# A change to a kernel

A Trainium2 kernel in raw Bass. Each change is traced through the code before it is run; then its result is given, and at the end why.

## The inputs

From the reference program:

~~~python
D_MODEL = 1024
BATCH = 1
SEQ = 1024
DEPTH = 2
CHUNK = 64
HEAD_DIM = 64
MIX_WIDTH = D_MODEL
H_A = 4
BAND_A = 9
REL_CLIP = 128
H_B = 4
KV_B = 2
WINDOW_B = 128
BAND_B = WINDOW_B // CHUNK
H_C = 4
DQK_C = HEAD_DIM // 2
DV_C = HEAD_DIM
H_D = 4
H_IDX = 4
D_IDX = 32
TOPK_MAX = 256
Q_BLOCK = 128
D_FF = 4 * D_MODEL
ROPE_THETA = 10000.0
LN_EPS = 1e-5
DEEPNORM_ALPHA = (2 * DEPTH) ** 0.25
DEEPNORM_BETA = (8 * DEPTH) ** -0.25
IN_SIZES = (
    H_A * HEAD_DIM, H_A * HEAD_DIM, H_A * HEAD_DIM,
    H_B * HEAD_DIM, KV_B * HEAD_DIM, KV_B * HEAD_DIM,
    H_C * 2 * DQK_C, H_C * 2 * DQK_C, H_C * DV_C,
    H_D * HEAD_DIM, HEAD_DIM, HEAD_DIM,
    H_IDX * D_IDX, D_IDX, H_IDX,
)
P_IN = sum(IN_SIZES)
kernel_name = "hybrid_chunk_causal_headgroups"
_drawn_inputs = setup_inputs
def setup_inputs(seed: int = 0) -> dict:
    key = jax.random.key(seed)
    ks = jax.random.split(key, 11)
    f32 = jnp.float32
    return {
        "x": jax.random.normal(ks[0], (BATCH, SEQ, D_MODEL), f32),
        "w_in": jax.random.normal(ks[1], (DEPTH, D_MODEL, P_IN), f32) * D_MODEL ** -0.5,
        "rel_bias": jax.random.normal(ks[2], (DEPTH, H_A, 2 * REL_CLIP + 1), f32) * 0.1,
        "sinks": jax.random.normal(ks[3], (DEPTH, H_B), f32) * 0.5,
        "diff_lambda": jax.random.normal(ks[4], (DEPTH, 4, DQK_C), f32) * 0.1,
        "diff_subln_g": 1.0 + 0.02 * jax.random.normal(ks[5], (DEPTH, DV_C), f32),
        "w_out": jax.random.normal(ks[6], (DEPTH, MIX_WIDTH, D_MODEL), f32) * (MIX_WIDTH ** -0.5 * DEEPNORM_BETA),
        "ln_g": 1.0 + 0.02 * jax.random.normal(ks[7], (DEPTH, 2, D_MODEL), f32),
        "ln_b": 0.02 * jax.random.normal(ks[8], (DEPTH, 2, D_MODEL), f32),
        "w_up": jax.random.normal(ks[9], (DEPTH, D_MODEL, D_FF), f32) * D_MODEL ** -0.5,
        "w_down": jax.random.normal(ks[10], (DEPTH, D_FF, D_MODEL), f32) * (D_FF ** -0.5 * DEEPNORM_BETA),
    }
def setup_inputs(seed=0):
    import zlib
    import numpy as np
    out = dict(_drawn_inputs(seed))
    spreads = {}
    factors = {'rel_bias': 32.944, 'sinks': 8.0, 'diff_lambda': 6.775, 'diff_subln_g': 8.0}
    for name, (base, spread) in spreads.items():
        noise = np.random.default_rng([zlib.crc32(name.encode()), seed]).standard_normal(out[name].shape)
        drawn = base * np.exp(spread * noise) if base else spread * noise
        out[name] = __import__('jax').numpy.asarray(drawn.astype(out[name].dtype))
    for name, factor in factors.items():
        out[name] = (out[name] * factor).astype(out[name].dtype)
    return out
~~~

## The kernel

This version passes the check below. Parts that the changes do not touch are left out, as marked.

~~~python
from contextlib import ExitStack
import numpy as np
import concourse.bass as bass
from concourse import mybir
F32 = mybir.dt.float32
F32R = mybir.dt.float32r
BF16 = mybir.dt.bfloat16
I32 = mybir.dt.int32
U8 = mybir.dt.uint8
ALU = mybir.AluOpType
ACT = mybir.ActivationFunctionType
AX_X = mybir.AxisListType.X
D_MODEL, SEQ, DEPTH, CHUNK, HD = 1024, 1024, 2, 64, 64
P = 128
TILES = SEQ // P
KT = D_MODEL // P
H = 4
# ... lines 18 to 20 left out
H_IDX, D_IDX = 4, 32
DQK_C = 32
LN_EPS = 1e-5
ALPHA = (2 * DEPTH) ** 0.25
BIG = 1e30
W = 512
BLK = 256
A_Q, A_K, A_V = 0, 256, 512
B_Q, B_K, B_V = 768, 1024, 1152
C_Q, C_K, C_V = 1280, 1536, 1792
D_Q, D_K, D_V = 2048, 2304, 2368
I_Q, P_IN = 2432, 2596
N_ABC, N_D, N_I = D_Q, I_Q - D_Q, P_IN - I_Q
GROUPS = [(I_Q, P_IN), (D_Q, I_Q)] + [(W * j, W * j + W) for j in (2, 3, 1, 0)]
RING = 4
# ... lines 36 to 39 left out
B_W = 2 * P
FF_CHUNKS = D_FF // W
FIRST_SEL = TOPK // P
SEL = list(range(FIRST_SEL, TILES))
SEL_N = [P * (i + 1) for i in SEL]
SEL_AT = [sum(SEL_N[:j]) for j in range(len(SEL))]
NSEL = len(SEL)
BY_DVE, BY_ACT = [4, 3, 1], [5, 2, 0]
COL = {j: c for c, j in enumerate(BY_DVE + BY_ACT)}
# ... lines 49 to 96 left out
RELEASE = _plan_releases()
HEADS = [(kind, h) for kind in "CABD" for h in range(H)]
DV = HD
JOBS = [(hd, m) for hd in range(len(HEADS)) for m in range(2 if HEADS[hd][0] == "C" else 1)]
C_JOBS = 2 * H
SCALE = {"A": HD ** -0.5, "B": HD ** -0.5, "C": DQK_C ** -0.5, "D": HD ** -0.5}
SLOT = [0, 1, 0, 1] + [2, 0, 1] * 4
# ... lines 104 to 118 left out
    for job, (hd, _) in enumerate(JOBS):
        kind = HEADS[hd][0]
# ... lines 121 to 125 left out
STEPS = list(_steps())
N_STEPS = len(STEPS)
FIRST_STEP = [min(n for n, z in enumerate(STEPS) if z[0] == j) for j in range(len(JOBS))] + [N_STEPS]
HALF_END = [n for n, z in enumerate(STEPS) if z[6]]
HALF_OF = {n: m for m, n in enumerate(HALF_END)}
LAG, TURN_LAG = 2, 5
LAST_STEPS = TURN_LAG + 1
def first_key(kind, i):
    return {"A": max(0, i - BAND_T + 1), "B": max(0, i - 1)}.get(kind, 0)
def pieces(job):
    kind = HEADS[JOBS[job][0]][0]
    for i in range(TILES):
# ... lines 138 to 141 left out
        if cut <= i:
            yield i, 1 if k0 < cut else 0, cut, i + 1
PIECES = [list(pieces(j)) for j in range(len(JOBS))]
PIECE_BASE = [sum(len(z) for z in PIECES[:j]) for j in range(len(JOBS) + 1)]
def at_step(n):
    if n >= N_STEPS:
# ... lines 148 to 177 stand in the diff
        S = {n: ctx.enter_context(nc.semaphore(n)) for n in sem_names}
        w_loaded = [ctx.enter_context(nc.semaphore(f"w_loaded{j}")) for j in range(RAW_RING)]
        stacked = [ctx.enter_context(nc.semaphore(f"stacked{j}")) for j in range(3)]
        const_loaded = ctx.enter_context(nc.semaphore("const_loaded"))
# ... lines 182 to 187 left out
        def tensor(name, shape, dtype, offset=None):
            size = int(np.prod(shape[1:])) * mybir.dt.size(dtype)
            return nc.alloc_sbuf_tensor_at(name, [P] + list(shape[1:]), dtype,
                                           offset=region(size) if offset is None else offset)
# ... lines 192 to 195 left out
        raw_i = tensor("raw_i", [P, TILES, N_I], F32, X0 + score_bytes)
        compared = tensor("compared", [P, 2, SEQ], U8)
        R1 = region(8 * D_MODEL * TILES)
        xhi = tensor("xhi", [P, KT, SEQ], F32R, R1)
# ... lines 200 to 207 stand in the diff
        r += 8 * H * P + 6 * P
        oe = [tensor(f"oe{j}", [P, W], F32, r + 4 * W * j) for j in range(2)]
        r += 8 * W
        mT = tensor("mT", [P, P], F32R, r)
# ... lines 212 to 216 left out
        R2 = region(4 * TILES * (N_ABC + N_D + 11))
        row = [BLK, BLK, V_ROW, BLK, BLK + 2, BLK, BLK, V_ROW]
        place = [R2 + 4 * TILES * sum(row[:b]) for b in range(9)]
        raw01 = tensor("raw01", [P, 2, TILES, BLK], F32, R2)
        raw = [raw01[:, 0], raw01[:, 1]] + [tensor(f"raw{b}", [P, TILES, row[b]], F32, place[b]) for b in range(2, 8)]
        v_a, v_c = (raw[b][:].rearrange("p t (h d) -> p t h d", d=HD + 1) for b in (2, 7))
# ... lines 223 to 228 stand in the diff
        ik = tensor("ik", [P, SEQ], F32R, R2 + 4 * SEQ * (4 + H_IDX))
        mhi = tensor("mhi", [P, KT, SEQ], F32R, R2)
        mlo = tensor("mlo", [P, KT, SEQ], F32R, R2 + 4 * KT * SEQ)
        hhi = [tensor(f"hhi{j}", [P, 4, SEQ], F32R, R2 + 32 * SEQ * j) for j in range(2)]
        hlo = [tensor(f"hlo{j}", [P, 4, SEQ], F32R, R2 + 32 * SEQ * j + 16 * SEQ) for j in range(2)]
        gain = tensor("gain", [P, D_MODEL], F32, R2 + 4 * TILES * N_ABC)
# ... lines 235 to 237 left out
        wlo = [tensor(f"wlo{j}", [P, W], F32R) for j in range(RING)]
        V0 = region(16 * SEQ)
        rot1 = tensor("rot1", [P, SEQ], F32, V0)
        rot2 = tensor("rot2", [P, SEQ], F32, V0 + 4 * SEQ)
        relu_i = [tensor(f"relu_i{j}", [P, SEQ], F32, V0 + 4 * SEQ * (2 + j)) for j in range(2)]
        hidden = [tensor(f"hidden{j}", [P, W], F32, V0 + 4 * W * j) for j in range(4)]
# ... lines 244 to 256 stand in the diff
        bias_lo = tensor("bias_lo", [P, H, 2 * P], F32R, R1 + blk_bytes + 8 * H * P)
        selmask = tensor("selmask", [P, 2 * sum(SEL_N)], BF16, X0)
        signs = tensor("signs", [P, 2, SEQ], BF16, X0 + score_bytes + 8 * SEQ)
        const_raw = tensor("const_raw", [P, 5 * P], F32, V0)
        ident_r = tensor("ident_r", [P, P], F32R)
        ident = ident_r[:].bitcast(F32)
        ident_bf = tensor("ident_bf", [P, P], BF16)
        cs64 = tensor("cs64", [P, 2, TILES, 32], F32)
        cs32 = tensor("cs32", [P, 2, TILES, 16], F32)
# ... lines 266 to 271 stand in the diff
        lam4 = tensor("lam4", [P, 4, DQK_C], F32, V0 + 8 * SEQ)
        lam0 = tensor("lam0", [P, 2], F32)
        subln = tensor("subln", [P, DV], F32)
        ldot = tensor("ldot", [P, 2], F32)
# ... lines 276 to 279 left out
        count = tensor("count", [P, NSEL], F32)
# ... lines 281 to 286 left out
        flip = tensor("flip", [P, NSEL], I32)
# ... lines 288 to 302 left out
        ps = ctx.enter_context(nc.psum_tensor("ps", [P, 8, W], F32))
        def block(c0, n, t0=0, nt=TILES):
            return raw[c0 // BLK][:, t0:t0 + nt, c0 % BLK:c0 % BLK + n]
        first = ctx.enter_context(ExitStack())
        blk = first.enter_context(nc.Block())
        @blk.sync
        def _(sp):
            sp.dma_start(const_raw[:, 0:P], ident_in).then_inc(const_loaded, 16)
            sp.dma_start(const_raw[:, P:5 * P], bmask_in).then_inc(const_loaded, 16)
            sp.dma_start(cs64[:], cs64_in).then_inc(const_loaded, 16)
            sp.dma_start(cs32[:], cs32_in).then_inc(const_loaded, 16)
            sp.dma_start(selc[:], selc_in).then_inc(const_loaded, 16)
            for t in range(TILES):
                sp.dma_start(x[:, t, :], x_in[0, P * t:P * t + P, :]).then_inc(x_first[t], 16)
            sp.wait_ge(const_loaded, 80)
# ... lines 318 to 358 left out
        def _(sp):
# ... lines 360 to 364 left out
            def stack(hd):
                kind, h = HEADS[hd]
                tiles, earlier = stacks[SLOT[hd]], slot_before(hd)
                sp.wait_ge(S["qk_lo"], 4 * (hd // 2 + 1))
                if earlier is not None:
# ... lines 370 to 387 stand in the diff
                                 ).then_inc(stacked[SLOT[hd]], 16)
            for n in range(N_SLABS):
                if n == STACK_SLAB:
                    for hd in range(len(HEADS)):
                        stack(hd)
                if n >= RAW_RING:
                    sp.wait_ge(S["w_lo"], n - RAW_RING + 1)
                src, k, a, b = slab_source(n)
                sp.dma_start(wraw[n % RAW_RING][:, 0:b - a],
                             src[bass.ds(layer, 1), P * k:P * k + P, a:b].rearrange("a p n -> (a p) n")
# ... lines 398 to 424 stand in the diff
                if n >= RING:
                    done, value = RELEASE[n - RING]
                    pool.wait_ge(S[done], value)
                if n in BY_SCALAR:
                    pool.wait_ge(S["w_hi_act"], BY_SCALAR.index(n) + 1)
# ... lines 430 to 433 left out
                nc.gpsimd.tensor_tensor(wlo[j][:, 0:w], loaded, whi[j][:, 0:w].bitcast(F32),
                                        ALU.subtract).then_inc(S["w_lo"], 1)
        @blk.tensor
        def _(pe):
# ... lines 438 to 471 left out
            turn_stream(of_x, 0, before=lambda t: pe.wait_ge(x_first[t], 16))
            pe.wait_ge(S["t_lo"], 16)
            def project(part):
                g, half = PARTS[part]
                def free(bank):
                    if half == 0:
                        pe.wait_ge(S["p_out"], bank + 1)
                    elif half == 1:
                        pe.wait_ge(S["p_out"], 8 + bank - 4 + 1)
                    elif g == 2:
                        pe.wait_ge(S["i_relu"], NSEL * H_IDX)
                    elif g > 2:
                        pe.wait_ge(S["p_out"], 8 * (g - 1) + bank + 1)
                a, b = GROUPS[g]
                tiles, bank0 = (range(TILES), 0) if half is None else (range(4 * half, 4 * half + 4), 4)
# ... lines 487 to 490 left out
            pe.wait_ge(S["p_out"], 4)
# ... lines 492 to 499 left out
            pe.wait_ge(S["p_out"], 16)
            pe.wait_ge(S["ik_lo"], 4)
            pe.wait_ge(S["i_stacked"], 16 * 3 * (H_IDX + 1))
            for v in range(NSEL * H_IDX):
# ... lines 504 to 507 left out
                for c in range(0, n, W):
                    e = min(n, c + W)
                    last = mm(ps[:, bank + c // W, 0:e - c], iq[h][0:3 * D_IDX, P * i:P * i + P],
                              ik[0:3 * D_IDX, c:e], start=True, stop=True)
# ... lines 512 to 527 stand in the diff
                    last = nc.tensor.transpose(ps[:, 4, P * t:P * t + P], src, ident)
                last.then_inc(S["qk_ready"], 1)
            def score(job, p):
                hd, m = JOBS[job]
                kind, h = HEADS[hd]
                i, _, ka, kb = PIECES[job][p]
# ... lines 534 to 543 stand in the diff
                if kind == "C":
                    q, k = tiles[2 * m:2 * m + 2]
                    last = mm(o, q[0:3 * DQK_C, at_q], k[0:3 * DQK_C, at_k], start=True, stop=not masked)
                else:
                    mm(o, tiles[0][:, at_q], tiles[1][:, at_k], start=True, stop=False)
                    last = mm(o, tiles[2][0:96, at_q], tiles[3][0:96, at_k], start=False, stop=not masked)
                if masked:
                    n = P * (kb - ka)
                    last = mm(o[:, n - CHUNK:n], first_half, minus_big[:], start=False, stop=True)
# ... lines 553 to 561 stand in the diff
                hd, m = JOBS[job]
                kind, h = HEADS[hd]
                if n == FIRST_STEP[job]:
                    pe.wait_ge(S["m_row"], 16 * (job + 1))
                    if kind == "A":
                        pe.wait_ge(S["bias_t_ready"], 1)
                    if kind == "D":
                        pe.wait_ge(S["masks_ready"], NSEL)
# ... lines 570 to 573 left out
                tiles = stacks[SLOT[hd]]
# ... lines 575 to 606 left out
            def pv(n):
                job, kt, a, b, half, fresh, end = STEPS[n]
                kind, h = HEADS[JOBS[job][0]]
                turn = 2 * job + half
                pe.wait_ge(S["p_done"], n + 1)
                if turn >= 2:
                    pe.wait_ge(S["o_evac"], turn - 1)
                mm(ps[0:HD + 1, 5 + turn % 2, P * (a - 4 * half):P * (b - 4 * half)], values(kind, h, kt),
# ... lines 615 to 624 stand in the diff
            pe.wait_ge(S["roped"], 1)
            for j in range(4):
                turn_qk(0, j)
            for p in range(len(PIECES[0])):
# ... lines 629 to 643 left out
            pe.wait_ge(S["mix_done"], 1)
            turn_stream(of_mix, 16)
            pe.wait_ge(S["t_lo"], 32)
            for half in range(2):
                for k in range(KT):
                    for g in range(2):
# ... lines 650 to 652 left out
                        for b in range(4):
                            t, bank = 4 * half + b, 4 * g + b
                            if k == 0 and half:
                                pe.wait_ge(S["o_sum"], bank + 1)
                            hi, lo = mhi[:, k, P * t:P * t + P], mlo[:, k, P * t:P * t + P]
# ... lines 658 to 660 left out
                            if k == KT - 1:
                                last.then_inc(S["o_ready"], 1)
                        if k < KT - 1:
                            last.then_inc(S["w_used"], 1)
            pe.wait_ge(S["o_sum"], 12)
            turn_stream(of_x, 32, range(4), lambda t: pe.wait_ge(S["ln_done"], t + 1))
            pe.wait_ge(S["o_sum"], 16)
# ... lines 668 to 709 left out
            def down_by_tokens(c):
                pe.wait_ge(S["u_lo"], 8 * (c + 1))
                for half in range(2):
                    for f in range(4):
                        for col in range(2):
# ... lines 715 to 717 left out
                            for b in range(4):
# ... lines 719 to 721 left out
                                hi, lo = (z[c % 2][:, f, P * t:P * t + P] for z in (hhi, hlo))
# ... lines 723 to 738 left out
        def _(act):
# ... lines 740 to 746 left out
            def weights_hi(slabs):
                for n in slabs:
                    done, value = RELEASE[n - RING]
# ... lines 750 to 755 left out
            def take_projection(g, tiles=range(TILES)):
                a, b = GROUPS[g]
                for t in tiles:
# ... lines 759 to 777 left out
                    last.then_inc(S["p_out"], 1)
# ... lines 779 to 788 left out
            for j in range(4):
                n, dst = (P, iq_parts[0]) if j < 2 else (D_IDX, ik_parts[0])
# ... lines 791 to 795 left out
            for h in range(H_IDX + 1):
                act.wait_ge(S["ik_lo"], 2 if h < H_IDX else 4)
                for j, part in enumerate((0, 1, 0) if h < H_IDX else (0, 0, 1)):
                    dst, src, row = (iq[h], iq_parts[part], D_IDX * h) if h < H_IDX else (ik, ik_parts[part], 0)
# ... lines 800 to 811 left out
            for bit in range(31):
                act.wait_ge(S["k_candidate"], bit + 1)
                for m, j in enumerate(BY_ACT):
# ... lines 815 to 817 left out
                    nc.scalar.activation(signs[:, (3 * bit + m) % 2, 0:n],
                                         scores[:, SEL_AT[j]:SEL_AT[j] + n], ACT.Sign,
                                         bias=cand[:, c:c + 1].bitcast(F32),
                                         accum_out=count[:, c:c + 1]).then_inc(S["k_counted"], 1)
                if bit + 1 in TAKE_AFTER:
                    take_projection(TAKE_AFTER[bit + 1])
            for g in range(2 + len(TAKE_AFTER), len(GROUPS)):
                take_projection(g)
            act.dma_start(bias_a[:], of_layer(bias_in).rearrange("h p n -> p h n")
                          ).then_inc(S["bias_loaded"], 16)
            act.dma_start(bias_raw[:], of_layer(bias_t_in).rearrange("h p n -> p h n")
# ... lines 829 to 838 stand in the diff
                kind, h = HEADS[hd]
                act.wait_ge(S["m_turned"], job + 1)
                if job:
                    act.wait_ge(S["m_row"], 16 * job)
                nc.scalar.activation(mT[0:TILES, :], ps[0:TILES, 4, 0:P], ACT.Copy).then_inc(S["m_copied"], 1)
                if kind == "B":
                    if h >= 2:
                        act.wait_ge(S["o_out"], 2 * job - 2)
                    nc.scalar.activation(es[:, h % 2, :], mr[:, job % 2, :].bitcast(F32), ACT.Exp, bias=sinks[:, h:h + 1],
                                         scale=SCALE["B"]).then_inc(S["es_ready"], 1)
                act.wait_ge(S["m_copied"], job + 1)
                row = stacks[SLOT[hd]][2 * m if kind == "C" else 2][96:97, :]
                act.dma_start(row.bitcast(F32), mT[0:TILES, :].bitcast(F32)).then_inc(S["m_row"], 16)
            def exponent(n):
# ... lines 853 to 856 left out
                nc.scalar.activation(probT[n % 4][:, 0:P * (b - a)], ps[:, 2 + n % 2, 0:P * (b - a)], ACT.Exp,
                                     scale=SCALE[HEADS[JOBS[job][0]][0]]).then_inc(S["p_done"], 1)
            def evacuate(turn):
                act.wait_ge(S["pv_done"], HALF_END[turn] + 1)
                if turn >= 2:
                    act.wait_ge(S["o_turned"], turn - 1)
                nc.scalar.activation(oe[turn % 2][0:65, :], ps[0:65, 5 + turn % 2, :], ACT.Copy).then_inc(S["o_evac"], 1)
# ... lines 864 to 875 left out
            def load_norm(j):
                for dst, src in ((gain, ln_g), (shift, ln_b)):
                    act.dma_start(dst[:], of_layer(src)[j:j + 1, :].partition_broadcast(P).rearrange(
                        "p a d -> p (a d)")).then_inc(S["gb_loaded"], 16)
            act.wait_ge(S["mix_done"], 1)
            act.dma_start(x[:], resid.rearrange("(t p) d -> p t d", p=P)).then_inc(S["x_loaded"], 16)
# ... lines 882 to 885 left out
            def relu(n):
                act.wait_ge(S["u_ready"], n + 1)
# ... lines 888 to 890 left out
                nc.scalar.activation(hidden[n % 4][:], ps[:, 2 * f + half, :], ACT.Relu).then_inc(S["u_relu"], 1)
# ... lines 892 to 914 left out
        def _(dve):
            v_ = nc.vector
            steps = [0]
            def then(ins):
                steps[0] += 1
                ins.then_inc(S["chain"], 1)
                dve.wait_ge(S["chain"], steps[0])
# ... lines 922 to 933 left out
            def split_lo(dst, hi, base, groups=range(16)):
                for n in groups:
                    t, c = divmod(n, 2)
                    dve.wait_ge(S["t_hi"], base + n + 1)
                    at_ = (slice(None), slice(4 * c, 4 * c + 4), slice(P * t, P * t + P))
                    v_.tensor_tensor(dst[at_], ps[:, turn_bank(base + n), :].rearrange("p (j q) -> p j q", j=4),
                                     hi[at_].bitcast(F32), ALU.subtract).then_inc(S["t_lo"], 1)
            def rope(v, heads, cs, half, t0, nt, scratch):
                v = v.rearrange("p t (h s d) -> p t h s d", s=2, d=half)
                a, b = v[:, :, :, 0, :], v[:, :, :, 1, :]
                shape = (P, nt, heads, half)
                cos, sin = (cs[:, j, t0:t0 + nt, :].unsqueeze(2).broadcast_to(shape) for j in range(2))
                n = nt * heads * half
                u, w = (z[:, 0:n].rearrange("p (t h d) -> p t h d", t=nt, h=heads) for z in scratch)
                v_.tensor_tensor(u, b, sin, ALU.mult)
                then(v_.tensor_tensor(w, a, sin, ALU.mult))
                v_.tensor_tensor(a, a, cos, ALU.mult)
                then(v_.tensor_tensor(b, b, cos, ALU.mult))
                v_.tensor_tensor(a, a, u, ALU.subtract)
                then(v_.tensor_tensor(b, b, w, ALU.add))
            split_lo(xlo, xhi, 0)
            dve.wait_ge(S["misc_loaded"], 64)
            for j in range(2):
                then(v_.tensor_tensor_reduce(out=ldum[:], in0=lam4[:, 2 * j, :], in1=lam4[:, 2 * j + 1, :],
                                             scale=1.0, scalar=0.0, op0=ALU.mult, op1=ALU.add,
# ... lines 959 to 969 left out
            for j in range(4):
                n, (hi, lo) = (P, iq_parts) if j < 2 else (D_IDX, ik_parts)
                at_ = (slice(0, n), slice(W * (j % 2), W * (j % 2) + W))
# ... lines 973 to 975 left out
            for v in range(NSEL * H_IDX):
# ... lines 977 to 981 left out
                if h == 0:
                    ins = v_.tensor_scalar(acc, r_, wi[:, i, 0:1], None, ALU.mult)
                else:
                    ins = v_.scalar_tensor_tensor(out=acc, in0=r_, scalar=wi[:, i, h:h + 1], in1=acc,
# ... lines 986 to 991 left out
            for j in range(NSEL):
                ins = v_.memset(scores[0:CHUNK, SEL_AT[j] + SEL_N[j] - CHUNK:SEL_AT[j] + SEL_N[j]], -3e38)
# ... lines 994 to 1010 left out
            for j in COL:
                ins = v_.tensor_scalar(seg(j), seg(j), sgn[:, COL[j]:COL[j] + 1], None, ALU.mult)
# ... lines 1013 to 1035 left out
            for j in COL:
                ins = v_.tensor_scalar(seg(j), seg(j), sgn[:, COL[j]:COL[j] + 1], None, ALU.mult)
            then(ins)
            dve.wait_ge(S["p_out"], 8 * 4)
            for c0 in (C_Q, C_K):
                rope(block(c0, BLK), 8, cs32, 16, 0, TILES, (rot1, rot2))
            v_.memset(flip[:], 0).then_inc(S["roped"], 1)
            def above():
                for j in COL:
                    then(compare(j, thr[:, COL[j]:COL[j] + 1], ALU.is_gt, count2))
                then(v_.tensor_scalar(count2[:], count2[:], -1.0, float(TOPK), ALU.mult, ALU.add))
            def select(j):
                n, c = SEL_N[j], COL[j]
                eq, run = late1[:, 0:n], late2[:, 0:n]
                then(v_.tensor_scalar(eq, seg(j), thr[:, c:c + 1], None, ALU.is_equal))
                then(v_.tensor_tensor_scan(run, eq, eq, 0.0, ALU.add, ALU.max))
                then(v_.scalar_tensor_tensor(out=eq, in0=run, scalar=count2[:, c:c + 1], in1=eq,
                                             op0=ALU.is_le, op1=ALU.mult))
                then(v_.scalar_tensor_tensor(out=eq, in0=seg(j), scalar=thr[:, c:c + 1], in1=eq,
                                             op0=ALU.is_gt, op1=ALU.add))
                mask = selmask[:, 2 * SEL_AT[j]:2 * SEL_AT[j] + n]
                v_.tensor_scalar(mask, eq, -1.0, BIG, ALU.add, ALU.mult).then_inc(S["masks_ready"], 1)
                dve.wait_ge(S["masks_ready"], j + 1)
# ... lines 1059 to 1061 left out
            def turn_bias():
# ... lines 1063 to 1067 left out
                v_.tensor_tensor(bias_lo[:], bias_raw[:], bias_hi[:].bitcast(F32), ALU.subtract
                                 ).then_inc(S["bias_t_ready"], 1)
            def largest(job, p):
                hd, m = JOBS[job]
                kind, h = HEADS[hd]
                i, c, ka, kb = PIECES[job][p]
                s_, n = PIECE_BASE[job] + p, P * (kb - ka)
                dve.wait_ge(S["s_ready"], s_ + 1)
                if s_ >= 2:
                    dve.wait_ge(S["s_max"], s_ - 1)
                if kind == "C" or (kind == "D" and i < FIRST_SEL):
                    add = zero[:, 0:1].broadcast_to((P, n))
                elif kind == "A":
                    add = bias_a[:, h, 2 * P - n:2 * P] if kb == i + 1 else farmask[:, 3 * P - n:3 * P]
                elif kind == "B":
                    add = bmask[:, B_W - n:B_W]
                else:
# ... lines 1085 to 1091 stand in the diff
                kind = HEADS[JOBS[job][0]][0]
                first = min([i for i, c, _, _ in PIECES[job] if c == 1], default=TILES)
                dve.wait_ge(S["s_max"], PIECE_BASE[job + 1])
                a, b = nm[:, job % 2, 0, :], nm[:, job % 2, 1, :]
                if first < TILES:
                    then(v_.tensor_tensor(a[:, first:TILES], a[:, first:TILES], b[:, first:TILES], ALU.min))
                v_.tensor_scalar(mr[:, job % 2, :], a, 1.0 / SCALE[kind], None, ALU.mult).then_inc(S["m_ready"], 1)
            def take_output(turn):
                job, half = divmod(turn, 2)
# ... lines 1101 to 1107 stand in the diff
                    then(v_.tensor_tensor(total, o[:, :, HD:65], es[:, h % 2, 4 * half:4 * half + 4].unsqueeze(2), ALU.add))
                    then(v_.reciprocal(rinv[:], rinv[:]))
                else:
                    then(v_.reciprocal(total, o[:, :, HD:65]))
                if m:
                    then(v_.tensor_scalar(rinv[:], rinv[:], nlam[:, 0:1], None, ALU.mult))
                at_ = mix[:, "ABCD".index(kind), 4 * half:4 * half + 4, HD * h:HD * h + HD]
                dst = other[:] if m else at_
                v_.tensor_tensor(dst, o[:, :, 0:HD], total.broadcast_to((P, 4, HD)), ALU.mult).then_inc(S["o_out"], 1)
                if m:
                    dve.wait_ge(S["o_out"], turn + 1)
# ... lines 1119 to 1124 left out
            def norm_c(t0):
                o = mix[:, 2, t0:t0 + 4, :].rearrange("p t (h d) -> p t h d", d=HD)
                shape = (P, 4, H, HD)
                sc = rs1[:, 4 * t0:4 * t0 + 16].rearrange("p (t h) -> p t h", t=4).unsqueeze(3)
                then(v_.tensor_tensor(o, o, sc.broadcast_to(shape), ALU.mult))
# ... lines 1130 to 1136 stand in the diff
                hd, m = JOBS[job]
                kind, h = HEADS[hd]
                if job == 0:
                    dve.wait_ge(S["bias_loaded"], 16)
                    then(v_.tensor_copy(far[:].unsqueeze(2), bias_a[:, :, 0:1]))
                if job in (1, 2):
                    scale_bias(2 * (job - 1))
                    scale_bias(2 * (job - 1) + 1)
                if job == 3:
                    dve.wait_ge(S["bias_t_loaded"], 16)
# ... lines 1147 to 1178 stand in the diff
                largest(0, p)
            row_max(0)
            for n in range(N_STEPS + LAST_STEPS):
                for p in pieces_at(n):
                    largest(at_step(n)[0] + 1, p)
                if pair_turn_at(n):
# ... lines 1185 to 1193 stand in the diff
            split_lo(mlo, mhi, 16)
            dve.wait_ge(S["x_loaded"], 16)
            def statistics(t, col):
                v_.bn_stats(bn[:, t, col, :], x[:, t, W * col:W * col + W]).then_inc(S["halves"], 1)
            def sum_out(half):
                for n in range(8 * half, 8 * half + 8):
                    g, t = n // 4 % 2, 4 * half + n % 4
                    dve.wait_ge(S["o_ready"], n + 1)
                    xs = x[:, t, W * g:W * g + W]
                    v_.scalar_tensor_tensor(out=xs, in0=xs, scalar=ALPHA, in1=ps[:, n % 8, :],
                                            op0=ALU.mult, op1=ALU.add).then_inc(S["o_sum"], 1)
                    if n > 8 * half:
                        dve.wait_ge(S["o_sum"], n)
                        statistics(4 * half + (n - 1) % 4, (n - 1) // 4 % 2)
                dve.wait_ge(S["o_sum"], 8 * half + 8)
                statistics(4 * half + 3, 1)
            def norm(t0, halves):
                dve.wait_ge(S["halves"], halves)
                for t in range(t0, t0 + 4):
                    ins = v_.bn_aggr(mv[:, t, :], bn[:, t, :, :])
# ... lines 1214 to 1216 left out
                for t in range(t0, t0 + 4):
# ... lines 1218 to 1220 left out
                    v_.scalar_tensor_tensor(out=xs, in0=xs, scalar=rs1[:, t - t0:t - t0 + 1], in1=shift[:],
                                            op0=ALU.mult, op1=ALU.add).then_inc(S["ln_done"], 1)
            sum_out(0)
            dve.wait_ge(S["gb_loaded"], 32)
# ... lines 1225 to 1229 left out
            def square(n):
                dve.wait_ge(S["u_relu"], n + 1)
                v_.tensor_tensor(hidden[n % 4][:], hidden[n % 4][:], hidden[n % 4][:], ALU.mult
                                 ).then_inc(S["u_square"], 1)
            def hidden_lo(n):
                c, f, half = hidden_place(n)
                at_ = (slice(None), f, slice(W * half, W * half + W))
                dve.wait_ge(S["u_hi"], n + 1)
                v_.tensor_tensor(hlo[c % 2][at_], hidden[n % 4][:], hhi[c % 2][at_].bitcast(F32),
                                 ALU.subtract).then_inc(S["u_lo"], 1)
# ... lines 1240 to 1245 left out
            def sum_down(first, count_):
                for n in range(first, first + count_):
# ... lines 1248 to 1250 left out
                    if c == 0:
                        ins = v_.scalar_tensor_tensor(out=xs, in0=xs, scalar=ALPHA, in1=ps[:, bank, :],
                                                      op0=ALU.mult, op1=ALU.add)
                    else:
                        ins = v_.tensor_tensor(xs, xs, ps[:, bank, :], ALU.add)
# ... lines 1256 to 1321 left out
~~~

## The check

Each version is built for the chip and then run in the instruction-level simulator with its race detector on. The run must end, and the outputs must be finite and agree with the reference within bounds. A version can fail by a data race, a semaphore race, a deadlock, NaN or inf, wrong values, a read of memory that it has not written, or a refusal by the build. The simulator fills memory that was never written with NaN and refuses most reads of bytes that still belong to an earlier tile.

## Change 1, to the kernel above

~~~diff
--- before.py
+++ after.py
@@ -148,30 +148,49 @@
         return len(JOBS) - 1, n - FIRST_STEP[-2], N_STEPS - FIRST_STEP[-2]
     j = STEPS[n][0]
     return j, n - FIRST_STEP[j], FIRST_STEP[j + 1] - FIRST_STEP[j]
+S_BANKS = (0, 1, 7)
 def pieces_at(n):
     j, g, total = at_step(n)
-    if j + 1 >= len(JOBS) or g >= total:
+    if j + 1 >= len(JOBS) or g >= total - 4:
         return []
-    span, count = -(-total * 5 // 8), len(PIECES[j + 1])
-    return [p for p in range(count) if p * span // count == g]
+    count = len(PIECES[j + 1])
+    return [p for p in range(count) if p * (total - 4) // count == g]
+def maxima_done_at(n):
+    j, g, total = at_step(n)
+    return j + 1 < len(JOBS) and g == total - 4
 def max_turn_at(n):
     j, g, total = at_step(n)
-    return j + 1 < len(JOBS) and g == -(-total * 5 // 8) + 1
-PAIR_JOB = {1: 1}
-for _p in range(2, len(HEADS) // 2):
-    PAIR_JOB[_p] = max(j for j, z in enumerate(JOBS) if z[0] == 2 * _p - 2)
+    return j + 1 < len(JOBS) and g == total - 3
+PAIR_AT = {1: (1, 1), 2: (5, 1), 3: (7, 1), 4: (8, 1), 5: (10, 1), 6: (11, 6), 7: (16, 1)}
+PARTS_OF = [0, 0, 0, 0, 1, 0, 1, 0]
 def pair_turn_at(n):
     j, g, _ = at_step(n)
-    for p, job in PAIR_JOB.items():
-        if job == j and 1 <= g <= 4:
-            return p, g - 1
+    for p, (job, first) in PAIR_AT.items():
+        if job == j and 0 <= g - first < 4:
+            return p, g - first
     return None
+def _misc_turns():
+    for j in range(4):
+        yield "qk_lo", 4 * 0 + j
+    yield "m_copied", 0
+    for n in range(N_STEPS + LAST_STEPS):
+        if pair_turn_at(n):
+            p, j = pair_turn_at(n)
+            yield "qk_lo", 4 * p + j
+        if max_turn_at(n):
+            yield "m_copied", at_step(n)[0] + 1
+        if n - TURN_LAG in HALF_OF:
+            yield "o_out", HALF_OF[n - TURN_LAG]
+MISC = list(_misc_turns())
+def misc_before(name, n):
+    at_ = MISC.index((name, n))
+    return MISC[at_ - 1] if at_ else None
 def build(nc, x_in, w_in, bias_in, sinks_in, lam_in, subln_in, w_out, ln_g, ln_b, w_up, w_down,
           ident_in, cs64_in, cs32_in, bmask_in, lam0_in, selc_in, bias_t_in, resid, out):
     with ExitStack() as ctx:
         sem_names = """w_hi w_hi_act w_lo w_used t_ready t_hi t_lo p_ready p_out i_rope i_turned i_out
             i_ready i_relu i_acc roped qk_ready s_ready s_max m_ready m_turned m_copied m_row st_ready p_done pv_done
-            o_evac o_turned o_out es_ready ones_set bias_t_loaded bias_t_ready masks_ready mix_done o_ready o_sum x_loaded gb_loaded ln_done u_ready u_relu u_square
+            o_evac o_turned o_out es_ready ones_set bias_t_loaded bias_t_ready masks_ready pool_chain pool_roped mix_done o_ready o_sum x_loaded gb_loaded ln_done u_ready u_relu u_square
             u_hi u_lo d_ready d_sum resid_saved halves stored misc_loaded bias_loaded bias_ready chain lam_exp lam_dot
             k_candidate k_counted
             qk_hi qk_lo ik_hi ik_lo i_stacked""".split()
@@ -200,8 +219,7 @@
         xlo = tensor("xlo", [P, KT, SEQ], F32R, R1 + 4 * KT * SEQ)
         mix = tensor("mix", [P, 4, TILES, W // 2], F32, R1)
         r = R1 + 4 * TILES * D_MODEL
-        q_parts = [tensor(f"q_part{j}", [P, SEQ], F32R, r + 4 * SEQ * j) for j in range(2)]
-        k_parts = [tensor(f"k_part{j}", [P, SEQ], F32R, r + 4 * SEQ * (2 + j)) for j in range(2)]
+        parts_at = r
         r += 16 * SEQ
         bias_a = tensor("bias_a", [P, H, 2 * P], F32, r)
         farmask = tensor("farmask", [P, 3 * P], BF16, r + 8 * H * P)
@@ -223,6 +241,8 @@
         v_b = raw[4][:, :, P:BLK + 2].rearrange("p t (h d) -> p t h d", d=HD + 1)
         raw_d = tensor("raw_d", [P, TILES, N_D + 1], F32, place[8])
         blk_bytes = 4 * TILES * BLK
+        q_parts, k_parts = ([[tensor(f"{side}_part{b}{j}", [P, SEQ], F32R, start + 4 * SEQ * (j0 + j)) for j in range(2)]
+                             for b, start in enumerate((parts_at, R2))] for side, j0 in (("q", 0), ("k", 2)))
         iq_parts = [tensor(f"iq_part{j}", [P, SEQ], F32R, R2 + 4 * SEQ * j) for j in range(2)]
         ik_parts = [tensor(f"ik_part{j}", [P, SEQ], F32R, R2 + 4 * SEQ * (2 + j)) for j in range(2)]
         iq = [tensor(f"iq{j}", [P, SEQ], F32R, R2 + 4 * SEQ * (4 + j)) for j in range(H_IDX)]
@@ -244,13 +264,13 @@
         assert score_bytes + 16 * SEQ <= 4 * SEQ * TILES + 512
         stacks = [[tensor(f"stack{s_}{j}", [P, SEQ], F32R, place + 4 * SEQ * j) for j in range(4)]
                   for s_, place in enumerate((X0 + score_bytes, V0, place[5]))]
-        late1 = tensor("late1", [P, SEQ], F32, place[7])
-        late2 = tensor("late2", [P, SEQ], F32, place[7] + 4 * SEQ)
+        late1 = tensor("late1", [P, SEQ], F32, V0)
+        late2 = tensor("late2", [P, SEQ], F32, V0 + 4 * SEQ)
         free_d = R1 + 3 * blk_bytes
-        junk = [tensor("junk", [P, SEQ], F32, free_d), late1]
+        junk = [tensor("junk", [P, SEQ], F32, free_d), tensor("junk_d", [P, SEQ], F32, place[7])]
         turn1 = tensor("turn1", [P, W], F32, free_d + 8 * W)
         turn2 = tensor("turn2", [P, W], F32, free_d + 12 * W)
-        squares = tensor("squares", [P, 4, BLK], F32, free_d + 8 * W)
+        squares = tensor("squares", [P, 4, BLK], F32, place[7] + 4 * SEQ)
         other = tensor("other", [P, 4, HD], F32, R1 + 8 * H * P)
         bias_raw = tensor("bias_raw", [P, H, 2 * P], F32, R1)
         bias_hi = tensor("bias_hi", [P, H, 2 * P], F32R, R1 + blk_bytes)
@@ -266,6 +286,7 @@
         bmask = tensor("bmask", [P, B_W], BF16)
         bmask_t = tensor("bmask_t", [P, B_W], BF16)
         zero = tensor("zero", [P, 1], F32)
+        zero_p = tensor("zero_p", [P, 1], F32)
         selc = tensor("selc", [P, 3, NSEL], F32)
         sinks = tensor("sinks", [P, H], F32)
         nsinks = tensor("nsinks", [P, H], F32)
@@ -370,18 +391,19 @@
                     sp.wait_ge(S["st_ready"], FIRST_STEP[max(j for j, z in enumerate(JOBS) if z[0] == earlier) + 1])
                 elif SLOT[hd] == 2:
                     sp.wait_ge(S["qk_ready"], 8)
-                    sp.wait_ge(S["ones_set"], 7)
+                    sp.wait_ge(S["ones_set"], 2)
                 r0 = HD * (h % 2)
+                qp, kp = (z[PARTS_OF[hd // 2]] for z in (q_parts, k_parts))
                 if kind == "C":
                     moves = [(tiles[2 * m + side], DQK_C * x, parts[x_part], r0 + DQK_C * m, DQK_C)
                              for m in range(2)
-                             for side, parts, order in ((0, q_parts, (0, 1, 0)), (1, k_parts, (0, 0, 1)))
+                             for side, parts, order in ((0, qp, (0, 1, 0)), (1, kp, (0, 0, 1)))
                              for x, x_part in enumerate(order)]
                 else:
                     rk = {"A": r0, "B": HD * (h // 2), "D": 0}[kind]
-                    moves = [(tiles[0], 0, q_parts[0], r0, HD), (tiles[0], HD, q_parts[1], r0, HD),
-                             (tiles[1], 0, k_parts[0], rk, HD), (tiles[1], HD, k_parts[0], rk, HD),
-                             (tiles[2], 0, q_parts[0], r0, HD), (tiles[3], 0, k_parts[1], rk, HD)]
+                    moves = [(tiles[0], 0, qp[0], r0, HD), (tiles[0], HD, qp[1], r0, HD),
+                             (tiles[1], 0, kp[0], rk, HD), (tiles[1], HD, kp[0], rk, HD),
+                             (tiles[2], 0, qp[0], r0, HD), (tiles[3], 0, kp[1], rk, HD)]
                 assert len(moves) == STACK_DMAS[kind]
                 for dst, to, src, row, n in moves:
                     sp.dma_start(dst[to:to + n, :].bitcast(F32), src[row:row + n, :].bitcast(F32)
@@ -398,27 +420,56 @@
                              ).then_inc(w_loaded[n % RAW_RING], 16)
         @blk.gpsimd
         def _(pool):
-            def ones_rows():
+            chained = [0]
+            def then(ins):
+                chained[0] += 1
+                ins.then_inc(S["pool_chain"], 1)
+                pool.wait_ge(S["pool_chain"], chained[0])
+            def fill(dst, value):
+                then(nc.gpsimd.memset(dst.bitcast(F32), value))
+            def turn(v, heads, t0, nt):
+                v = v.rearrange("p t (h s d) -> p t h s d", s=2, d=HD // 2)
+                a, b = v[:, :, :, 0, :], v[:, :, :, 1, :]
+                shape = (P, nt, heads, HD // 2)
+                cos, sin = (cs64[:, j, t0:t0 + nt, :].unsqueeze(2).broadcast_to(shape) for j in range(2))
+                u, w = (z[:, 0:nt * heads * (HD // 2)].rearrange("p (t h d) -> p t h d", t=nt, h=heads) for z in (turn1, turn2))
+                then(nc.gpsimd.tensor_tensor(u, b, sin, ALU.mult))
+                then(nc.gpsimd.tensor_tensor(w, a, sin, ALU.mult))
+                then(nc.gpsimd.tensor_tensor(a, a, cos, ALU.mult))
+                then(nc.gpsimd.tensor_tensor(b, b, cos, ALU.mult))
+                then(nc.gpsimd.tensor_tensor(a, a, u, ALU.subtract))
+                then(nc.gpsimd.tensor_tensor(b, b, w, ALU.add))
+            def beside_attention():
                 pool.wait_ge(S["roped"], 1)
                 pool.wait_ge(S["w_lo"], STACK_SLAB)
-                for m, (slot, side) in enumerate(((0, 1), (0, 3), (1, 1), (1, 3))):
-                    nc.gpsimd.memset(stacks[slot][side][96:97, :].bitcast(F32), 1.0).then_inc(S["ones_set"], 1)
-                    pool.wait_ge(S["ones_set"], m + 1)
+                for slot in range(2):
+                    for side in (1, 3):
+                        fill(stacks[slot][side][96:97, :], 1.0)
+                nc.gpsimd.memset(zero_p[:], 0.0).then_inc(S["ones_set"], 1)
+                pool.wait_ge(S["ones_set"], 1)
+                pool.wait_ge(S["p_out"], 8 * len(GROUPS))
+                for t0 in (0, 4):
+                    turn(block(B_Q, BLK, t0, 4), 4, t0, 4)
+                turn(block(B_K, P), 2, 0, TILES)
+                nc.gpsimd.memset(zero_p[:], 0.0).then_inc(S["pool_roped"], 1)
+                pool.wait_ge(S["pool_roped"], 1)
                 pool.wait_ge(S["qk_ready"], 8)
-                nc.gpsimd.memset(stacks[2][3][HD:96, :].bitcast(F32), 0.0).then_inc(S["ones_set"], 1)
-                pool.wait_ge(S["ones_set"], 5)
-                nc.gpsimd.memset(stacks[2][2][HD:96, :].bitcast(F32), 0.0).then_inc(S["ones_set"], 1)
-                pool.wait_ge(S["ones_set"], 6)
+                fill(stacks[2][3][HD:96, :], 0.0)
+                fill(stacks[2][2][HD:96, :], 0.0)
                 nc.gpsimd.memset(stacks[2][3][96:97, :].bitcast(F32), 1.0).then_inc(S["ones_set"], 1)
+                pool.wait_ge(S["ones_set"], 2)
+                for t0 in range(0, TILES, 2):
+                    turn(raw_d[:, t0:t0 + 2, 0:5 * HD], 5, t0, 2)
+                nc.gpsimd.memset(zero_p[:], 0.0).then_inc(S["pool_roped"], 1)
+                pool.wait_ge(S["pool_roped"], 2)
                 for slot, hd in ((0, 2), (1, 3)):
-                    pool.wait_ge(S["ones_set"], 7 + slot)
                     pool.wait_ge(S["st_ready"], FIRST_STEP[2 * hd + 2])
                     nc.gpsimd.memset(stacks[slot][3][HD:96, :].bitcast(F32), 0.0).then_inc(S["ones_set"], 1)
-                pool.wait_ge(S["ones_set"], 9)
+                    pool.wait_ge(S["ones_set"], 3 + slot)
             rounded = 0
             for n in range(N_SLABS):
                 if n == STACK_SLAB:
-                    ones_rows()
+                    beside_attention()
                 _, _, a, b = slab_source(n)
                 j, w, loaded = n % RING, b - a, wraw[n % RAW_RING][:, 0:b - a]
                 pool.wait_ge(w_loaded[n % RAW_RING], 16 * (n // RAW_RING + 1))
@@ -512,16 +563,17 @@
                 last.then_inc(S["i_ready"], 1)
             for part in range(3, len(PARTS)):
                 project(part)
+            def misc_wait(name, n):
+                before = misc_before(name, n)
+                if before:
+                    pe.wait_ge(S[before[0]], before[1] + 1)
             def turn_qk(p, j):
                 kind, h = HEADS[2 * p]
                 q = {"A": A_Q, "B": B_Q, "C": C_Q, "D": 0}[kind] + HD * h
                 k = {"A": A_K + HD * h, "B": B_K, "C": C_K + HD * h, "D": D_K - D_Q}[kind]
                 if j == 0 and kind in "BD":
-                    pe.wait_ge(S["roped"], 2 if kind == "B" else 3)
-                if 4 * p + j:
-                    pe.wait_ge(S["qk_lo"], 4 * p + j)
-                if p and j == 0:
-                    pe.wait_ge(S["m_copied"], PAIR_JOB[p] + 1)
+                    pe.wait_ge(S["pool_roped"], 1 if kind == "B" else 2)
+                misc_wait("qk_lo", 4 * p + j)
                 for t in range(4):
                     tt, c = 4 * (j % 2) + t, q if j < 2 else k
                     src = raw_d[:, tt, c:c + P] if kind == "D" else raw[c // BLK][:, tt, c % BLK:c % BLK + P]
@@ -534,10 +586,10 @@
                 s_ = PIECE_BASE[job] + p
                 if p == 0 and m == 0:
                     pe.wait_ge(stacked[SLOT[hd]], stacked_count(hd))
-                    pe.wait_ge(S["ones_set"], max(4, min(9, hd + 3)))
-                if s_ >= 2:
-                    pe.wait_ge(S["s_max"], s_ - 1)
-                o = ps[:, s_ % 2, 0:P * (kb - ka)]
+                    pe.wait_ge(S["ones_set"], max(1, min(4, hd - 2)))
+                if s_ >= 3:
+                    pe.wait_ge(S["s_max"], s_ - 2)
+                o = ps[:, S_BANKS[s_ % 3], 0:P * (kb - ka)]
                 masked = kb == i + 1 and (kind == "C" or (kind == "D" and i < FIRST_SEL))
                 at_q, at_k = slice(P * i, P * i + P), slice(P * ka, P * kb)
                 tiles = stacks[SLOT[hd]]
@@ -553,9 +605,7 @@
                 last.then_inc(S["s_ready"], 1)
             def turn_max(job):
                 pe.wait_ge(S["m_ready"], job + 1)
-                pe.wait_ge(S["qk_lo"], 4 * (1 + max([0] + [p for p in PAIR_JOB if PAIR_JOB[p] < job])))
-                if job:
-                    pe.wait_ge(S["m_copied"], job)
+                misc_wait("m_copied", job)
                 nc.tensor.transpose(ps[0:TILES, 4, 0:P], mr[:, job % 2, :].bitcast(F32), ident).then_inc(S["m_turned"], 1)
             def score_t(n):
                 job, kt, a, b, _, _, _ = STEPS[n]
@@ -615,10 +665,9 @@
                    probT[n % 4][:, 0:P * (b - a)], start=fresh, stop=end).then_inc(S["pv_done"], 1)
             def turn_out(turn):
                 pe.wait_ge(S["o_evac"], turn + 1)
-                if turn:
-                    pe.wait_ge(S["o_out"], turn)
+                misc_wait("o_out", turn)
                 for t in range(4):
-                    last = nc.tensor.transpose(ps[:, 7, 65 * t:65 * t + 65], oe[turn % 2][0:65, P * t:P * t + P],
+                    last = nc.tensor.transpose(ps[:, 4, 65 * t:65 * t + 65], oe[turn % 2][0:65, P * t:P * t + P],
                                                ident[0:65, 0:65])
                 last.then_inc(S["o_turned"], 1)
             pe.wait_ge(S["p_out"], 8 * len(GROUPS))
@@ -829,10 +878,11 @@
                           ).then_inc(S["bias_t_loaded"], 16)
             def take_turn(p, j):
                 act.wait_ge(S["qk_ready"], 4 * p + j + 1)
-                if j == 0 and p >= 1:
-                    for hd in (2 * p - 2, 2 * p - 1):
+                earlier = [e for e in range(p) if PARTS_OF[e] == PARTS_OF[p]]
+                if j == 0 and earlier:
+                    for hd in (2 * earlier[-1], 2 * earlier[-1] + 1):
                         act.wait_ge(stacked[SLOT[hd]], stacked_count(hd))
-                dst = (q_parts if j < 2 else k_parts)[0][:, W * (j % 2):W * (j % 2) + W]
+                dst = (q_parts if j < 2 else k_parts)[PARTS_OF[p]][0][:, W * (j % 2):W * (j % 2) + W]
                 nc.scalar.activation(dst, ps[:, 4, :], ACT.Copy).then_inc(S["qk_hi"], 1)
             def take_max(job):
                 hd, m = JOBS[job]
@@ -1085,7 +1135,7 @@
                     at_ = 2 * SEL_AT[i - FIRST_SEL]
                     add = selmask[:, at_ + P * ka:at_ + P * kb]
                 v_.tensor_tensor_reduce(
-                    out=junk[kind == "D"][:, W * (s_ % 2):W * (s_ % 2) + n], in0=ps[:, s_ % 2, 0:n], in1=add, scale=-SCALE[kind],
+                    out=junk[kind == "D"][:, W * (s_ % 2):W * (s_ % 2) + n], in0=ps[:, S_BANKS[s_ % 3], 0:n], in1=add, scale=-SCALE[kind],
                     scalar=nsinks[:, h:h + 1] if kind == "B" else 3e38,
                     op0=ALU.add, op1=ALU.min, accum_out=nm[:, job % 2, c, i:i + 1]).then_inc(S["s_max"], 1)
             def row_max(job):
@@ -1101,7 +1151,7 @@
                 hd, m = JOBS[job]
                 kind, h = HEADS[hd]
                 dve.wait_ge(S["o_turned"], turn + 1)
-                o = ps[:, 7, 0:260].rearrange("p (t d) -> p t d", d=65)
+                o = ps[:, 4, 0:260].rearrange("p (t d) -> p t d", d=65)
                 total = rinv[:].unsqueeze(2)
                 if kind == "B":
                     dve.wait_ge(S["es_ready"], h + 1)
@@ -1130,7 +1180,7 @@
                 then(v_.tensor_tensor(o, o, subln[:].unsqueeze(1).unsqueeze(1).broadcast_to(shape), ALU.mult))
             def take_lo(p, j):
                 at_ = (slice(None), slice(W * (j % 2), W * (j % 2) + W))
-                hi, lo = q_parts if j < 2 else k_parts
+                hi, lo = (q_parts if j < 2 else k_parts)[PARTS_OF[p]]
                 dve.wait_ge(S["qk_hi"], 4 * p + j + 1)
                 v_.tensor_tensor(lo[at_], ps[:, 4, :], hi[at_].bitcast(F32), ALU.subtract).then_inc(S["qk_lo"], 1)
             def between(job):
@@ -1147,32 +1197,16 @@
                     turn_bias()
                     then(v_.memset(farmask[:], 0.0))
                     then(v_.memset(farmask[CHUNK:P, 0:CHUNK], -BIG))
-                if job in (4, 5):
-                    rope(block(B_Q, BLK, 4 * (job - 4), 4), 4, cs64, 32, 4 * (job - 4), 4, (turn1, turn2))
-                if job == 6:
-                    rope(block(B_K, P), 2, cs64, 32, 0, TILES, (turn1, turn2))
-                    v_.memset(flip[:], 0).then_inc(S["roped"], 1)
-                if job in (7, 8):
-                    for t0 in (4 * (job - 7), 4 * (job - 7) + 2):
-                        rope(raw_d[:, t0:t0 + 2, 0:5 * HD], 5, cs64, 32, t0, 2, (turn1, turn2))
-                if job == 8:
-                    v_.memset(flip[:], 0).then_inc(S["roped"], 1)
-                if job == 9:
-                    above()
-                if job == 10:
-                    select(0)
-                    select(1)
-                if job == 11:
-                    select(2)
-                if job in (12, 13, 14):
-                    select(job - 9)
                 if job in (8, 9):
                     square_c(4 * (job - 8))
-                if job == 11:
+                if job == 10:
                     then(v_.tensor_scalar(ms[:], ms[:], 1.0 / HD, LN_EPS, ALU.mult, ALU.add))
                     rsqrt(ms[:], 32, rs1[:], rs2[:], rsi)
-                if job in (15, 16):
-                    norm_c(4 * (job - 15))
+                if job in (11, 16):
+                    norm_c(4 * (job // 16))
+            above()
+            for j in range(NSEL):
+                select(j)
             for j in range(4):
                 take_lo(0, j)
             for p in range(len(PIECES[0])):
@@ -1185,9 +1219,8 @@
                     take_lo(*pair_turn_at(n))
                 if n - TURN_LAG in HALF_OF:
                     take_output(HALF_OF[n - TURN_LAG])
-                if n < N_STEPS and at_step(n)[1] == -(-at_step(n)[2] * 5 // 8):
-                    if at_step(n)[0] + 1 < len(JOBS):
-                        row_max(at_step(n)[0] + 1)
+                if maxima_done_at(n):
+                    row_max(at_step(n)[0] + 1)
                     between(at_step(n)[0])
             dve.wait_ge(S["o_out"], 2 * len(JOBS))
             v_.memset(flip[:], 0).then_inc(S["mix_done"], 1)
~~~

### Trace

1. The diff, hunk by hunk.
 - Helpers: `S_BANKS = (0, 1, 7)`; new `pieces_at`, `maxima_done_at`, `max_turn_at`, `PAIR_AT`, `PARTS_OF`; `MISC` lists the users of PSUM bank 4; semaphores `pool_chain` and `pool_roped` are added.
 - `q_parts`/`k_parts` become two sets, one at `parts_at`, one at `R2`.
 - `late1`/`late2` move from `place[7]` to `V0` and `V0 + 4 * SEQ`; `junk_d` takes `place[7]`; `squares` moves to `place[7] + 4 * SEQ`; `zero_p` is new.
 - sync queue: `ones_set` 7 becomes 2; parts are chosen by pair.
 - gpsimd queue: the `ones_rows` fills now go through `pool_chain`, and rotary work for B and D is added.
 - tensor queue: `misc_wait`, `pool_roped` waits, `ones_set` 1 to 4, three score banks, `turn_out` on bank 4.
 - scalar queue: `take_turn` waits only for the earlier pair in its parts set.
 - vector queue: rope calls leave `between`; `above()` and all `select(j)` now run before `take_lo(0, j)`.

2. Second parts set. It covers `R2` to `R2 + 16 * SEQ`, which is 16384 bytes. `raw01` is `[P, 2, TILES, BLK]` fp32, 2 × 8192 = 16384 bytes, so the set lies exactly on the A_Q and A_K blocks. Does it overwrite A data still to be turned? `PARTS_OF` gives set 1 to pairs 4 and 6. Pair 3, the last A pair, is turned at `(7, 1)` and pair 4 at `(8, 1)`. `act.wait_ge(S["qk_ready"], 4 * p + j + 1)` asks for 17 at pair 4, after all 16 turns of pairs 0 to 3. This closes.

3. Set reuse. Pair 5 reuses set 0 after pair 3, and pair 6 reuses set 1 after pair 4. `earlier[-1]` names that previous user, and the wait is on `stacked` of both its heads. For pair 6 at `(11, 6)` that is heads 8 and 9. Head 9 is in slot 1 after head 6 (job 10), so its stacking needs `st_ready` at `FIRST_STEP[11]`, which lies before step 6 of job 11. No cycle appears here.

4. gpsimd rotary scratch. `turn1` and `turn2` are 2048 bytes each at `free_d + 4096` and `free_d + 6144`. The largest call is 4 × 4 × 32 = 512 floats, 2048 bytes; the D call is 2 × 5 × 32 = 320 floats. `free_d` is the D quarter of `mix`. Those bytes were `xhi`, whose last readers are the projections, and `pool.wait_ge(S["p_out"], 8 * len(GROUPS))` follows them. D outputs are written only in jobs 16 to 19, long after pair 6 waited on `pool_roped` 2. Operands are all SBUF fp32, with no PSUM, so they are legal on that engine. Each instruction is followed by a wait on `pool_chain`, which meets the Trainium skill's GPSIMD warning that consecutive Pool instructions are no barrier between cores.

5. `squares` and `junk_d`. `place[7]` holds `v_c`, 8 × 260 × 4 = 8320 bytes if `V_ROW` is 4 × 65, as the `v_c` rearrange implies. `squares` occupies 4096 to 8192 of it. `square_c` runs in `between(8)`, at g = total − 4. The vector queue has by then taken turn 15, the last C output, whose half ended one step before job 8 and is taken at g = 4. With causal totals of about 12, g = 8 is later. `junk_d` serves only D maxima from job 15 on. Both close.

6. PSUM banks. Scores use banks 0, 1, 7 with `s_ - 2` maxima awaited at `s_ >= 3`: s_ = 3 reuses bank 0 and waits for `s_max` 1, the maximum of s_ = 0. Transposed scores use 2 and 3, outputs use 5 and 6, and bank 4 serves the three kinds in `MISC`. `misc_wait` makes each user wait for the previous entry's consumer. Within a step the vector queue does `take_lo` before `take_output` before `row_max`. `turn_max` at g = total − 3 needs the `row_max` of g = total − 4, which is earlier. The PE step loop is left out, so its order cannot be compared with `_misc_turns`.

7. `late1`/`late2` at their new place. Which tensors share `V0`? `rot1` and `rot2` do, and they are used by `rope` before `roped` on the same vector queue. So does slot 1: `(X0 + score_bytes, V0, place[5])` with `place + 4 * SEQ * j`. `stacks[1][0]` is `V0`, and `stacks[1][1]` is `V0 + 4 * SEQ`, which is exactly `late2`.

8. Who writes `stacks[1][1]`? The sync queue does, by `stack(1)`, and gpsimd fills its row 96. The sync queue first waits `S["qk_lo"]` for `4 * (hd // 2 + 1)` = 4. Those increments come from `take_lo(0, j)`, issued after the selects on the vector queue, and `select` ends each j with a wait on `masks_ready`. The DMA is therefore ordered after `late2`'s last use.

9. The gpsimd fill. `beside_attention` does `pool.wait_ge(S["roped"], 1)`, then `pool.wait_ge(S["w_lo"], STACK_SLAB)`, then for slot 0 and 1 and side 1 and 3 `fill(stacks[slot][side][96:97, :], 1.0)`. The third fill is slot 1, side 1: partition 96, bytes `V0 + 4096` to `V0 + 8192`. `w_lo` is incremented by gpsimd itself, so it orders nothing against the vector queue. The `p_out` wait comes after the fills and belongs to the scalar queue.

10. Where is `roped` raised? At `v_.memset(flip[:], 0).then_inc(S["roped"], 1)`, right after the C rope and before `above()`. After it the vector queue runs `above()` and then `select(0)` to `select(NSEL - 1)`. Each select does `then(v_.tensor_tensor_scan(run, eq, eq, 0.0, ALU.add, ALU.max))` with `run = late2[:, 0:n]`, all 128 partitions, n at least 384 and 1024 for the last tile, and then reads `run`.

11. Could anything order the two? For the fill to come first, the vector queue would need a wait on `pool_chain`, on `ones_set` or on something that follows the fill. `above` and `select` as printed wait only on `chain` and `masks_ready`. For the select to come first, gpsimd would need a wait on `masks_ready`, `qk_lo`, a later vector semaphore or something that follows one of them, and before the third fill it has only `roped` 1 and its own counts. Before the change `late2` was at `place[7] + 4 * SEQ`, disjoint from slot 1, and `roped` 1 covered `rot2`, the only vector scratch there. With the move, that wait signals too early. Partition 96 of `late2` is written by both queues, with no order, on every run.

12. The value effect. If the fill lands first, a later scan puts running counts in row 96 in place of the ones that carry the row maximum, and C scores of slot 1 go wrong. If it lands between scan and compare, partition 96's selection can be spoiled. Side 3 at `V0 + 12288` lies beyond both late tensors, and the slot 0 fills are in another region, so only this one clashes.

13. Weighing. The parts, scratch and score-bank changes close. The PE order over bank 4 cannot be fully traced, but nothing printed shows a cycle there. The unordered pair on `late2` and `stacks[1][1]` row 96 is present on every schedule and occurs at the start of attention, before any output exists. The race detector should report it ahead of any wrong value. The forecast is a data race in SBUF between the gpsimd fill and the vector select.

Verdict before the run: it fails with a data race (chance of passing: 4 in 100).

### Result

The version failed with a data race.

~~~text
RaceCondition: Single-core race (core 0)
WRITE(stack11_123) without proper synchronization with prior op READ(late2_131) which is DVE instruction #333, but this WRITE is only synchronized with DVE instructions through #313.
Prior Instruction I-13862 : DVE TensorScalarPtr wait:S[chain]>=177 out=[dt.float32@late1_130_set:[[1024, 128], [1, 640]]] in=[dt.float32@late2_131_set:[[1024, 128], [1, 640]], dt.float32@count2_164_set+4:[[6, 128], [1, 1]], dt.float32@late1_130_set:[[1024, 128], [1, 640]]] op0=AluOpType.is_le reverse0=False op1=AluOpType.mult reverse1=False apply_transpose=False is_tensor_scalar_addr=False is_scalar_tensor_tensor=True is_tensor_tensor_scan=False negate_second_output=False  update:S[chain]++1
Current Instruction I-1952 :  PL Memset wait:S[pool_chain]>=2 out=[dt.float32@stack11_123_set+98304:[[1024, 1], [1, 1024]]] mode=Const constant=1065353216  update:S[pool_chain]++1
~~~

## Trying a fix

Steps 9 to 11 found it: the PL Memset of `stack11` row 96 (98304 is partition 96) is ordered only through DVE #313, before #333 reads `late2`. gpsimd must wait past every select; `qk_lo` 1 follows them all.

~~~diff
--- before.py
+++ after.py
@@ -442,4 +442,5 @@
             def beside_attention():
                 pool.wait_ge(S["roped"], 1)
+                pool.wait_ge(S["qk_lo"], 1)
                 pool.wait_ge(S["w_lo"], STACK_SLAB)
                 for slot in range(2):
~~~

`take_lo(0, 0)` stands after every `select(j)` on the vector queue, so its `qk_lo` increment orders all uses of `late2` before the fill. No cycle is likely: pair 0 needs no fill, and gpsimd already waited for `p_out` at `8 * len(GROUPS)` in the same function. The remaining risk is a hidden second fault, chiefly in the bank 4 order over left-out loops or in the moved scratch. Chance of passing: 77 in 100.

The patched version passed the check.

The run confirms that the fill of row 96 was the fault and that the wait on `qk_lo` 1 removes it; no cycle or second fault showed. The patched version was not run on a chip. It cures the fault with more order than needed: the fills now also wait for the first of pair 0's four turns and its two copies. The slot 0 and side 3 fills, which clash with nothing, and the rotary work behind them on the gpsimd queue now wait for the selects too.

## Why change 1 failed

The deciding rule, from the code and the message, is that a write to reused bytes must be ordered after their last use. In the first kernel `late2` lay at `place[7] + 4 * SEQ`, apart from slot 1, so `roped` was enough.

A result on a chip could go wrong: the Trainium skill calls unsynchronised access by independent engines a real hazard. A fill that lands early loses the ones in row 96 to a scan (not run).

The trace in hindsight. The trace's forecast was right, and steps 7 to 11 decided it.

Step 1 is false in "the `ones_rows` fills now go through `pool_chain`": six of nine do; the `stacks[2][3][96:97, :]` memset and the two in the slot loop still raise `ones_set`.

Step 9 is false in "The `p_out` wait ... belongs to the scalar queue": it is `pool.wait_ge(S["p_out"], ...)` on gpsimd, and the scalar queue raises the count.

Step 11 is too wide in "before the third fill it has only `roped` 1 and its own counts": that holds inside `beside_attention`, but for the slabs before `STACK_SLAB` the same queue also waits on `w_loaded`, from slab `RING` on also on the `RELEASE` counts, and for the slabs in `BY_SCALAR` on `w_hi_act`. The message shows that none of these orders the fill late enough. Its "the only vector scratch there" passes over `hidden[2]` and `hidden[3]`, which lie on the same bytes but are used only in the later feed-forward part.

Step 5's "totals of about 12" and its `V_ROW` size rest on left-out lines, and step 6 leaves the PE order over bank 4 open. The patched version passed with both places unchanged, which settles them for the check only.

To carry over. When scratch is moved onto a buffer that another engine fills afterwards, check that the fill is ordered after the scratch's last use, by a wait on that use or on something that follows it, and not only after an earlier milestone.
